# A change to a kernel

A Trainium2 kernel in raw Bass. Each change is traced through the code before it is run; then its result is given, and at the end why.

## The inputs

From the reference program:

~~~python
D_MODEL = 1024
BATCH = 1
SEQ = 512
DEPTH = 1
N_META = 16
GRID_W = 64
Q_BLOCK = 128
ROPE_THETA = 10000.0
MLA_HEADS = 4
Q_LORA = 256
KV_LORA = 128
NOPE_DIM = 128
ROPE_DIM = 64
V_DIM = 128
QK_DIM = NOPE_DIM + ROPE_DIM
GQA_HEADS = 4
GQA_KV_HEADS = 2
GQA_DIM = 128
AXIAL_HALF = GQA_DIM // 2
MLA_WIDTH = MLA_HEADS * V_DIM
GQA_WIDTH = GQA_HEADS * GQA_DIM
MIX_WIDTH = MLA_WIDTH + GQA_WIDTH
IN_SPLITS = (Q_LORA, KV_LORA, ROPE_DIM, GQA_HEADS * GQA_DIM, GQA_KV_HEADS * GQA_DIM, GQA_KV_HEADS * GQA_DIM)
IN_COLS = sum(IN_SPLITS)
IN_OFFSETS = tuple(int(o) for o in np.cumsum(IN_SPLITS)[:-1])
N_EXPERTS = 32
TOP_K = 4
D_FF = D_MODEL
SWIGLU_LIMIT = 7.0
SWIGLU_ALPHA = 1.702
RMS_EPS = 1e-6
LN_EPS = 1e-5
DEEPNORM_ALPHA = (2.0 * DEPTH) ** 0.25
DEEPNORM_BETA = (8.0 * DEPTH) ** -0.25
CHUNK = 64
N_PREV_CHUNKS = 8
BAND = (N_PREV_CHUNKS + 1) * CHUNK
HEAD_DIM = 64
H_A = 8
H_B = 4
V_DIM_B = 2 * HEAD_DIM
W_A = H_A * HEAD_DIM
QK_B = H_B * 2 * HEAD_DIM
REL_CLIP = 128
def setup_inputs(seed=0):
    out = dict(first_inputs(seed))
    for name, value in second_inputs(seed + 1).items():
        if name != "x":
            out[name + "_2"] = value
    return out
def setup_inputs(seed=0):
    import zlib
    import numpy as np
    out = dict(_drawn_inputs(seed))
    spreads = {}
    factors = {'b_router': 3.862,
     'b_gate_up': 8.0,
     'b_down': 5.836,
     'b_gate_2': 6.491,
     'rel_bias_2': 3.876,
     'lambda_q1_2': 8.0,
     'lambda_k1_2': 8.0,
     'lambda_q2_2': 64.0,
     'lambda_k2_2': 51.616,
     'subln_g_2': 5.459,
     'ln1_b_2': 2.712,
     'ln2_b_2': 2.797}
    for name, (base, spread) in spreads.items():
        noise = np.random.default_rng([zlib.crc32(name.encode()), seed]).standard_normal(out[name].shape)
        drawn = base * np.exp(spread * noise) if base else spread * noise
        out[name] = __import__('jax').numpy.asarray(drawn.astype(out[name].dtype))
    for name, factor in factors.items():
        out[name] = (out[name] * factor).astype(out[name].dtype)
    return out
~~~

## The kernel

This version passes the check below. Parts that the changes do not touch are left out, as marked.

~~~python
import math
from contextlib import ExitStack
import concourse.bass as bass
from concourse import mybir
F32 = mybir.dt.float32
I32 = mybir.dt.int32
U32 = mybir.dt.uint32
F32R = mybir.dt.float32r
ALU = mybir.AluOpType
ACT = mybir.ActivationFunctionType
AX = mybir.AxisListType
P = 128
D = 1024
KD = D // P
S = 512
NT = S // P
META = 16
# ... lines 18 to 25 left out
E, TOPK = 32, 4
T = 128
EMBED_ORDER = (4, 0, 1, 2, 3)
XTRA = (S * TOPK - E) // T
ITEMS = E + XTRA
LAST = E - 1
OVER = ITEMS + 1 - LAST
# ... lines 33 to 39 left out
SW = 4096
NW, NH = 3, 2
PIECES = 4
# ... lines 43 to 47 left out
DH = 64
# ... lines 49 to 53 left out
TWO_PI_PARTS = (6.28125, 0.0019350051879882812, 3.0199160695e-07)
CHAINS = {
# ... lines 56 to 62 stand in the diff
    "scores_psum": [("s_psum", 32), ("sa_psum", 32), ("sb_psum", 32)],
    "probs_psum": [("pT_psum", 32), ("pTa_psum", 32), ("pTb_psum", 16)],
# ... lines 65 to 73 left out
    "std_act": [("o_std", 2), ("ob_std", 1)],
    "ln_var": [("ln0_var", 5)] + [(f"ln{n}_var", 4) for n in range(1, 5)],
# ... lines 76 to 82 stand in the diff
    "inv_dve": [("inv", 32), ("inva", 16), ("b_inv", 16)],
# ... lines 84 to 92 stand in the diff
    "added": [("pos_in", 16)],
    "places_dve": [("placed", 4)],
# ... lines 95 to 108 left out
def build(nc, A, out):
    ctx = ExitStack()
    with ctx:
# ... lines 112 to 117 left out
        sem = Sems()
# ... lines 119 to 122 left out
        PS = ctx.enter_context(nc.psum_tensor("PS", [P, 8, 512], F32))
# ... lines 124 to 137 left out
        meta_i = sb("meta_i", [1, 32], I32)
        tl_i = sb("tl_i", [P, ITEMS + 1], I32)
        tl_c = sb("tl_c", [P, 1], I32)
        to_i = sb("to_i", [P, ITEMS + 1], I32)
        to_c = sb("to_c", [P, 1], I32)
        xs = sb("xs", [P, 720])
        ident, permG, permB, triu, ones = (cm[:, i, :] for i in range(5))
        EPS_LN, EPS_1, EPS_2, INV, SGN = (colc[:, i:i + 1] for i in range(5))
        TOKID1, PAD1, PMOD = colc[:, 6:10], colc[:, 10:11], colc[:, 11:12]
        def v(at, *shape, parts=P, of=act):
            n = 1
            for x in shape:
                n *= x
            a = of[0:parts, at:at + n]
            if len(shape) == 2:
                a = a.rearrange("p (a b) -> p a b", a=shape[0])
            if len(shape) == 3:
                a = a.rearrange("p (a b c) -> p a b c", a=shape[0], b=shape[1])
            return a
# ... lines 157 to 190 left out
        H1 = ring[:, 20480:24576].rearrange("p (t d) -> p t d", t=NT)
# ... lines 192 to 195 left out
        RT = 25600
# ... lines 197 to 202 left out
        gate = v(RT + 864, NT, TOPK)
        gsum = v(RT + 880, NT)
        grec = v(RT + 884, NT)
        rankp = v(RT + 888, NT * TOPK)
        slotf = v(RT + 904, NT * TOPK)
        itemf = v(RT + 920, NT * TOPK)
        cntc = v(RT + 936, 1, parts=E)
        xc = v(RT + 937, 1, parts=E)
        prec = v(RT + 938, 1, parts=E)
        xt2 = v(RT + 939, 3, parts=E)
        Fm = v(RT + 942, 32, parts=E)
        last_at = v(RT + 974, 1)
# ... lines 215 to 226 stand in the diff
        iotas = v(11776, P)
        GT = part(5120, NT, P, parts=3 * E)
        Gf3 = part(5744, NT, 3 * E)
        bd3 = part(3072, D, parts=3 * E)
        bd = v(4096, D, parts=3 * E)
# ... lines 232 to 234 left out
        yb = v(3072, D)
        aThi, aTlo = part(4096, 2, 4 * T), part(5120, 2, 4 * T)
        bias2 = part(6144, 2 * D)
        bgu = v(0, 2 * D, parts=2 * E)
        xThi, xTlo = part(8192, KD, T), part(9216, KD, T)
        xg = v(10240, D)
        selall = v(11264, ITEMS + 1)
        sel = part(11312, P)
        slot_gate = v(11440, ITEMS + 1)
# ... lines 244 to 307 left out
        def past(name, value):
            on, base = BASE.get(name, (name, 0))
            return sem[on], base + value
        def signal(name, by=1):
            given[name] = given.get(name, 0) + by
            return sem[BASE.get(name, (name, 0))[0]]
        def latest(name):
            return past(name, given[name])
        def put(name, b):
            on = signal(name)
            where[name, given[name]] = b
            return on
        def bank_of(name, n):
            return PS[:, where[name, n], :]
        @block.tensor
        def _(eng):
# ... lines 324 to 328 left out
            def mm(o, lhsT, rhs, first=True, last=True, **kw):
                return eng.matmul(o, lhsT, rhs, start=first, stop=last, **kw)
# ... lines 331 to 529 left out
            def project(g, t):
                eng.wait_ge(*past("oT_out", NT * g + t + 1))
                rows = slice(t * P, (t + 1) * P)
                for hf in range(2):
                    n, cols = 8 * g + 2 * t + hf, slice(hf * 512, (hf + 1) * 512)
# ... lines 535 to 556 left out
            def take(b, name, value):
                eng.wait_ge(*free[b])
                free[b] = past(name, value)
            def ranks(t):
                b = (5, 3, 4, 5)[t]
                take(b, "first_hot", 2 * t + 1)
                for s_ in range(t + 1):
                    if s_ == t:
                        eng.wait_ge(*past("tile_routed", 3 * t + 3))
                    ins = mm(PS[:, b, 0:E], triu if s_ == t else ones, Mm[:, s_, :], s_ == 0, s_ == t)
                ins.then_inc(put("rank_psum", b), 1)
            ranks(0)
            cur[0] = 0
            turn_tile(NT - 1)
# ... lines 571 to 595 stand in the diff
                eng.wait_ge(*past("token_hot", t + 1))
                for j in range(TOPK):
                    ins = mm(PS[:, 4, 0:2 * E], OHs[:, TOPK * t + j, :], listing[:, TOPK * t + j, :], t + j == 0,
                             t + j == NT + TOPK - 2)
            ins.then_inc(put("list_psum", 4), 1)
            def prefixes():
                eng.wait_ge(*past("extras", 1))
                take(5, "prefix_out", 2)
                mm(PS[:, 5, 0:E + 1], xc.to_broadcast([E, P]), triu[0:E, 0:E + 1])
                mm(PS[0:E, 5, 64:65], triu[0:E, 0:E], xc).then_inc(put("prefix_psum", 5), 1)
            def turn_gates():
                eng.wait_ge(*past("gates_split", 1))
                take(4, "gT_out", 1)
                for t in range(NT):
                    ins = eng.transpose(PS[0:3 * E, 4, t * P:(t + 1) * P], Gf3[:, t, :].bitcast(F32), ident)
                ins.then_inc(put("gT_psum", 4), 1)
            def extras_of():
                eng.wait_ge(*past("extra_of", 1))
# ... lines 614 to 631 stand in the diff
                                        gb[:, hh, :].rearrange("s (m j) -> s j m", j=4)[:, j, :], ident)
                ins.then_inc(sem[f"act_turned{hh}"], 1)
            eng.sem_inc(sem["down_used"], 4)
            def bf3(banks, lhs, c, kk, first, last, place=None, halves=range(2)):
                hi = W1hi[c % CS if place is None else place]
# ... lines 637 to 644 left out
            def base(n):
                t, hf = n // 2, n % 2
                if n == 0:
                    eng.wait_ge(*past("gT_out", 1))
# ... lines 649 to 651 left out
                mm(PS[:, b, :], GT[:, t, :], bd3[:, hf * 512:(hf + 1) * 512]).then_inc(put("base_psum", b), 1)
            def bias(hh, first):
                for n in range(2):
                    cols = slice((2 * hh + n) * 512, (2 * hh + n + 1) * 512)
                    ins = mm(PS[:, 2 * hh + n, :], sel, bias2[:, cols], first, not first)
                return ins
            def first_gate_up():
# ... lines 659 to 661 left out
                for c in range(8):
                    hh = c // 4
                    if c == 4:
                        eng.wait_ge(*past("bias_lo", 2))
# ... lines 666 to 670 left out
                    if c == 3:
                        eng.wait_ge(sem["sel_ready"], 1)
                        eng.wait_ge(*past("bias_lo", 1))
                        eng.wait_ge(*past("bias_padded", 1))
# ... lines 675 to 680 left out
                    if c >= 4:
                        base(2 * c - 8)
# ... lines 683 to 689 stand in the diff
                    eng.wait_ge(sem[f"lin_sat{hh}"], i)
                    eng.wait_ge(sem[f"glu_act{hh}"], i)
                    bias(hh, True)
                    for c in range(4 * hh, 4 * hh + 4):
                        eng.wait_ge(sem["low"], count_high(i, c))
                        for kk in range(2):
# ... lines 696 to 705 stand in the diff
                turn_rows()
            def turn_gated(i, hh):
# ... lines 708 to 710 left out
            def down(i):
                eng.wait_ge(sem["down_free"], i)
                for hh in range(2):
                    eng.wait_ge(sem[f"aT_low{hh}"], i)
                    for c in range(8 + 2 * hh, 10 + 2 * hh):
                        eng.wait_ge(sem["low"], count_high(i, c))
                        for kk in range(2):
                            j = 2 * (c % 2) + kk
                            ins = bf3(4, (aThi[:, hh, j * T:(j + 1) * T], aTlo[:, hh, j * T:(j + 1) * T]), c, kk,
                                      hh == 0 and j == 0, hh == 1 and j == 3)
                        ins.then_inc(sem["down_used"], 1)
                        if c == 10:
                            turn_gated(i, 0)
                turn_gated(i, 1)
            def last_gate_up(i, hh):
                eng.wait_ge(sem[f"lin_sat{hh}"], i)
                eng.wait_ge(sem[f"glu_act{hh}"], i)
                for n in range(2):
                    cols = slice((2 * hh + n) * 512, (2 * hh + n + 1) * 512)
                    mm(PS[:, 2 * hh + n, :], sel, bias2[:, cols], True, False)
                for c in range(4 * hh, 4 * hh + 4):
                    eng.wait_ge(sem["low"], count_last(i, "gate_up", c))
                    for kk in range(2):
                        k = 2 * (c % 4) + kk
                        ins = bf3(2 * hh, (xThi[:, k, :], xTlo[:, k, :]), c, kk, False, k == KD - 1,
                                  place_last("gate_up", c))
# ... lines 737 to 739 left out
                return bf3(4, (aThi[:, hh, j * T:(j + 1) * T], aTlo[:, hh, j * T:(j + 1) * T]), c, kk,
                           hh == 0 and j == 0, hh == 1 and j == 3, place_last(kind, c), **kw)
# ... lines 742 to 752 stand in the diff
            n_extra = eng.value_load(meta_i[0:1, 17:18], min_val=0, max_val=XTRA)
            with eng.Fori(0, XTRA) as o:
                with eng.If(o < n_extra):
                    gate_up(o + LAST)
                    down(o + LAST)
            final = n_extra + LAST
# ... lines 759 to 761 left out
            eng.wait_ge(sem["down_free"], final)
# ... lines 763 to 772 left out
            eng.wait_ge(sem["down_free"], final + 1)
# ... lines 774 to 873 left out
            def scores_a(q):
# ... lines 875 to 879 left out
                for e in range(2):
                    rows = slice(DH * e, DH * (e + 1))
# ... lines 882 to 1064 left out
        def _(eng):
# ... lines 1066 to 1142 left out
            n_extra = eng.value_load(meta_i[0:1, 17:18], min_val=0, max_val=XTRA)
# ... lines 1144 to 1203 left out
        def _(eng):
# ... lines 1205 to 1217 left out
            def centre(n):
                t = EMBED_ORDER[n]
                rows = P if t < NT else META
# ... lines 1221 to 1223 left out
            for n, t in enumerate(EMBED_ORDER):
                rows = P if t < NT else META
# ... lines 1226 to 1359 left out
            eng.wait_ge(*past("mix_psum", 16))
            def gate_exp(t):
                eng.wait_ge(*past("tile_routed", 3 * t + 2))
                A_(gate[:, t, :], v8[:, t, 0:TOPK], ACT.Exp, bias=grec[:, t:t + 1],
                          accum_out=gsum[:, t:t + 1]).then_inc(signal("gate_exp"), 1)
# ... lines 1365 to 1369 left out
            A_(small[:, 44:46], small[:, 42:44], ACT.Exp).then_inc(signal("lam_exp"), 1)
            eng.wait_ge(*past("logits_psum", NT))
            for t in range(NT):
                eng.wait_ge(*past("tile_routed", 3 * t + 3))
                A_(listing[:, TOPK * t:TOPK * (t + 1), 0:E], OH[:, TOPK * t:TOPK * (t + 1), :], ACT.Copy,
                   scale=TOKID1[:, t:t + 1]).then_inc(signal("token_hot"), 1)
            eng.wait_ge(*past("bias_one", 1))
            for hh in range(2):
# ... lines 1378 to 1389 stand in the diff
            def sigmoid(i, hh, again=True):
                eng.wait_ge(sem["gate_up_used"], 8 * i + (4 * hh + 4))
                if again:
                    eng.wait_ge(sem[f"glu_act{hh}"], i)
                gate_up = PS[:, 2 * hh:2 * hh + 2, :].rearrange("s b (m e) -> s b m e", e=2)
                A_(sg[:, hh, :].rearrange("s (b m) -> s b m", b=2), gate_up[:, :, :, 0], ACT.Sigmoid,
                   scale=1.702).then_inc(sem[f"sig_done{hh}"], 1)
            def act_high(i, hh):
                eng.wait_ge(sem[f"act_turned{hh}"], i)
                A_(aThi[:, hh, :], PS[:, 6 + hh, :], ACT.Copy).then_inc(sem[f"aT_high{hh}"], 1)
            def take_product(i):
                eng.wait_ge(sem["down_used"], 4 * i)
                eng.wait_ge(sem["added"], 16 * i - 16)
                A_(yb, PS[:, 4:6, :].rearrange("p a b -> p (a b)"), ACT.Copy,
                   scale=slot_gate[:, bass.ds(i - 2, 1)]).then_inc(sem["down_free"], 1)
            eng.sem_inc(sem["down_free"], 1)
            def item(i, second=False):
                if not second:
                    chunk_high(i, 0)
                chunk_high(i, 1)
                act_high(i, 0)
                chunk_high(i, 2)
                chunk_high(i, 3)
                act_high(i, 1)
                if not second:
                    take_product(i)
                for c in range(4, 8):
                    chunk_high(i, c)
                sigmoid(i, 0)
                for c in range(8, CH):
                    chunk_high(i, c)
                sigmoid(i, 1)
                rows_high(i + 1)
            eng.wait_ge(*past("prefix_psum", 1))
            A_(prefix, bank_of("prefix_psum", 1)[:, 0:E + 1], ACT.Copy).then_inc(signal("prefix_out"), 1)
            A_(prec, bank_of("prefix_psum", 1)[0:E, 64:65], ACT.Copy).then_inc(signal("prefix_out"), 1)
            chunk_high(0, 6, first=True)
            eng.wait_ge(*past("router_in", 80))
            eng.wait_ge(*past("list_psum", 1))
            A_(bd3, bd, ACT.Copy).then_inc(signal("bd_high"), 1)
            eng.wait_ge(*past("gated", 1))
# ... lines 1431 to 1440 stand in the diff
            item(1, second=True)
            with eng.Fori(2, LAST) as i:
                item(i)
            eng.wait_ge(sem["meta_ready"], 1)
            n_extra = eng.value_load(meta_i[0:1, 17:18], min_val=0, max_val=XTRA)
            with eng.Fori(0, XTRA) as o:
                with eng.If(o < n_extra):
                    item(o + LAST)
# ... lines 1449 to 1484 left out
            def split_piece(n, m):
                cols = slice(m * SW // PIECES, (m + 1) * SW // PIECES)
# ... lines 1487 to 1502 left out
            for m in range(PIECES):
                cols = slice(m * SW // PIECES, (m + 1) * SW // PIECES)
# ... lines 1505 to 1645 left out
            for t in range(NT):
                ln_std(4, t + 1, t)
                for hf in range(2):
                    cols = slice(hf * 512, (hf + 1) * 512)
# ... lines 1650 to 1653 left out
        def _(eng):
            ts, tt, stt = eng.tensor_scalar, eng.tensor_tensor, eng.scalar_tensor_tensor
# ... lines 1656 to 1690 left out
            def centring(n):
                t = EMBED_ORDER[n]
                rows = P if t < NT else META
# ... lines 1694 to 1729 left out
            def square(j):
                xs, _, need = job(j)
# ... lines 1732 to 1734 left out
                for m, x in enumerate(xs):
                    w = x.shape[1]
                    tok = tt(sqb[:, j % 2, m * S:m * S + w], x, x, ALU.mult)
                    if m == len(xs) - 1:
                        tok.then_inc(signal("squared"), 1)
            def scale(j):
                xs, gs, _ = job(j)
# ... lines 1742 to 1807 left out
            def take_heads(g, t):
                n, rows = NT * g + t + 1, slice(t * P, (t + 1) * P)
# ... lines 1810 to 1898 left out
            def first_hot(t):
                eng.wait_ge(*past("rank_psum", t + 1))
                eng.tensor_copy(R2[:, t, :], bank_of("rank_psum", t + 1)[:, 0:E]).then_inc(
                    signal("first_hot"), 1)
# ... lines 1903 to 1920 left out
            eng.tensor_reduce(rankp, picked, AX.X, ALU.add).then_inc(signal("dve_step"), 1)
# ... lines 1922 to 1931 left out
            def base(n):
# ... lines 1933 to 1935 left out
                stt(x, x, ALPHA, bank_of("base_psum", n + 1), ALU.mult, ALU.add).then_inc(signal("based"), 1)
            def swiglu(i, hh, again=True):
                eng.wait_ge(sem[f"sig_done{hh}"], i + 1)
                gate_up = PS[:, 2 * hh:2 * hh + 2, :].rearrange("s b (m e) -> s b m e", e=2)
# ... lines 1940 to 1947 left out
                stt(gb[:, hh, :], gb[:, hh, :], GLU_TOP, lb[:, hh, :], ALU.min, ALU.mult).then_inc(
                    sem[f"a_ready{hh}"], 1)
            def act_low(i, hh):
                eng.wait_ge(sem[f"aT_high{hh}"], i)
                tt(aTlo[:, hh, :], PS[:, 6 + hh, :], aThi[:, hh, :].bitcast(F32), ALU.subtract).then_inc(
                    sem[f"aT_low{hh}"], 1)
            def list_items():
                listed = bank_of("list_psum", 1)
                ts(pad, listed[:, 0:LAST], 0.0, PAD1, ALU.is_equal, ALU.mult).then_inc(signal("dve_step"), 1)
                eng.wait_ge(*latest("dve_step"))
# ... lines 1958 to 1964 stand in the diff
                ts(meta_i[0:1, 1:18], of[0:1, 0:17], float(LAST), None, ALU.min).then_inc(signal("over_named"), 1)
                ts(selall[:, LAST:ITEMS], of[:, 0:XTRA + 1], float(LAST), PMOD, ALU.min, ALU.is_equal).then_inc(
# ... lines 1967 to 1989 stand in the diff
                chunk_low(i, 2)
                chunk_low(i, 3)
                act_low(i, 1)
                for c in range(4, 8):
                    chunk_low(i, c)
# ... lines 1995 to 2002 stand in the diff
                chunk_low(0, c)
            swiglu(0, 0, again=False)
# ... lines 2005 to 2010 left out
            eng.wait_ge(*past("lam_exp", 1))
            tt(lamn, small[:, 45:46], small[:, 44:45], ALU.subtract).then_inc(signal("dve_step"), 1)
# ... lines 2013 to 2016 left out
            base(6)
# ... lines 2018 to 2025 stand in the diff
            with eng.Fori(0, XTRA) as o:
                with eng.If(o < n_extra):
                    item(o + LAST)
            final = n_extra + LAST
            def last_low(kind, c):
                eng.wait_ge(sem["high"], count_last(final, kind, c))
                tt(W1lo[c], W1[c], W1hi[place_last(kind, c)].bitcast(F32), ALU.subtract).then_inc(sem["low"], 1)
# ... lines 2033 to 2048 left out
            eng.tensor_copy(place_of, tl_c[:, :]).then_inc(signal("dve_step"), 1)
# ... lines 2050 to 2057 left out
            def split_piece(n, m):
                cols = slice(m * SW // PIECES, (m + 1) * SW // PIECES)
# ... lines 2060 to 2069 left out
            def low_product(n):
                eng.wait_ge(*past("y_hi", n + 1))
                cols = slice(n * 512, (n + 1) * 512)
# ... lines 2073 to 2104 left out
                eng.tensor_reduce(small[:, 32:34], e, AX.X, ALU.max).then_inc(signal("dve_step"), 1)
# ... lines 2106 to 2171 left out
            def heads_low(g, tiles=range(NT)):
                for t in tiles:
                    rows = o2_rows(t, g)
# ... lines 2175 to 2251 left out
        def _(eng):
# ... lines 2253 to 2303 left out
            eng.tensor_copy(maskb, hank.bitcast(I32)).then_inc(signal("pool_step"), 1)
# ... lines 2305 to 2318 left out
            eng.iota(iotas, [[1, P]], base=0, channel_multiplier=0, allow_small_or_imprecise_dtypes=True).then_inc(
                signal("iotas_in"), 1)
            eng.wait_ge(*latest("iotas_in"))
            eng.wait_ge(*past("sines", 2))
# ... lines 2323 to 2328 left out
            ts(selall[:, 0:LAST], iotas[:, 0:LAST], PMOD, None, ALU.is_equal).then_inc(signal("sel_made"), 1)
            eng.wait_ge(*latest("sel_made"))
            eng.tensor_copy(sel, selall[:, 0:1].to_broadcast([P, P])).then_inc(sem["sel_ready"], 1)
            eng.wait_ge(*past("bias_in", 32))
            up = bgu.rearrange("e (m t) -> e m t", t=2)[:, :, 1]
            ts(up, up, 1.0, None, ALU.add).then_inc(signal("bias_one"), 1)
            eng.wait_ge(*latest("bias_one"))
# ... lines 2336 to 2348 stand in the diff
            eng.wait_ge(*latest("pool_step"))
            tt(xc, xt2[:, 0:1], xt2[:, 1:2], ALU.add).then_inc(signal("pool_step"), 1)
            eng.wait_ge(*latest("pool_step"))
            tt(xc, xc, xt2[:, 2:3], ALU.add).then_inc(signal("extras"), 1)
            for t in range(NT):
                eng.wait_ge(*past(f"h1_{t}_out", 16))
            eng.wait_ge(*past("tokens_listed", 1))
            def gather(n):
                eng.sem_inc(sem["pool_passed"], 1)
                eng.tensor_copy(tl_c[:, :], tl_i[:, bass.ds(n, 1)]).then_inc(sem["rows_named"], 1)
                eng.wait_ge(sem["rows_named"], n)
                eng.sem_inc(sem["pool_passed"], 1)
# ... lines 2361 to 2366 stand in the diff
                    sem["sel_ready"], 1)
# ... lines 2368 to 2372 left out
            def count_past():
                eng.wait_ge(*past("prefix_out", 2))
                eng.tensor_copy(Fm[:, 16:17], xc).then_inc(signal("pool_step"), 1)
                tt(prec, prec, xc, ALU.add).then_inc(signal("pool_step"), 1)
                eng.wait_ge(*latest("pool_step"))
                ts(Fm[:, 0:16], iotas[0:E, 0:16], prec, None, ALU.is_ge).then_inc(signal("extra_of"), 1)
                ts(first_item, prefix[:, 0:E], float(LAST), None, ALU.add).then_inc(signal("pool_step"), 1)
                ts(last_at, prefix[:, E:E + 1], float(LAST), None, ALU.add).then_inc(signal("pool_step"), 1)
                eng.wait_ge(*latest("pool_step"))
                ts(first_item[:, LAST:E], first_item[:, LAST:E], last_at, -1.0, ALU.subtract, ALU.add).then_inc(
                    signal("pool_step"), 1)
                ts(beyond, R2, float(T), None, ALU.is_ge).then_inc(signal("pool_step"), 1)
                ts(more_past, R2, float(2 * T), None, ALU.is_ge).then_inc(signal("pool_step"), 1)
                eng.wait_ge(*latest("pool_step"))
                tt(tiles_past, beyond, more_past, ALU.add).then_inc(signal("pool_step"), 1)
# ... lines 2388 to 2390 left out
                tt(tiles_past, tiles_past, more_past, ALU.add).then_inc(signal("pool_step"), 1)
                tt(beyond, beyond, across(first_item), ALU.mult).then_inc(signal("pool_step"), 1)
                eng.wait_ge(*latest("pool_step"))
                tt(beyond, beyond, tiles_past, ALU.add).then_inc(signal("pool_step"), 1)
                ts(more_past, tiles_past, -float(T), None, ALU.mult).then_inc(signal("pool_step"), 1)
                eng.wait_ge(*latest("pool_step"))
                tt(more_past, more_past, R2, ALU.add).then_inc(signal("pool_step"), 1)
                ts(beyond[:, :, 0:LAST], beyond[:, :, 0:LAST], -1.0, None, ALU.add).then_inc(signal("pool_step"), 1)
                ts(beyond[:, :, LAST:E], beyond[:, :, LAST:E], last_at, None, ALU.add).then_inc(signal("pool_step"), 1)
                eng.wait_ge(*latest("pool_step"))
            def pick(x, to):
                for t in range(NT):
                    chosen = slice(TOPK * t, TOPK * (t + 1))
                    tt(picked[:, chosen, :], OH[:, chosen, :], x[:, t:t + 1, :].to_broadcast([P, TOPK, E]),
                       ALU.mult).then_inc(signal("pool_step"), 1)
                eng.wait_ge(*latest("pool_step"))
                n = E // 2
                while n > 1:
                    tt(picked[:, :, 0:n], picked[:, :, 0:n], picked[:, :, n:2 * n], ALU.add).then_inc(
                        signal("pool_step"), 1)
                    eng.wait_ge(*latest("pool_step"))
                    n //= 2
                tt(to.rearrange("p (k o) -> p k o", o=1), picked[:, :, 0:1], picked[:, :, 1:2], ALU.add).then_inc(
# ... lines 2414 to 2442 stand in the diff
                eng.tensor_copy(to_c[:, :], to_i[:, bass.ds(i - 2, 1)]).then_inc(sem["places_named"], 1)
                eng.wait_ge(sem["places_named"], i - 1)
# ... lines 2445 to 2453 stand in the diff
            def item(i):
                next_rows(i)
# ... lines 2456 to 2475 stand in the diff
                with eng.If(o < n_extra):
                    item(o + LAST)
            final = n_extra + LAST
            add_product(final)
            eng.wait_ge(sem["rows_in"], 16 * final)
            eng.sem_inc(sem["pool_passed"], 1)
            eng.tensor_copy(tl_c[:, :], to_i[:, bass.ds(final, 1)]).then_inc(sem["last_named"], 1)
            add_product(final + 1)
# ... lines 2484 to 2524 left out
def constants():
# ... lines 2526 to 2538 left out
    cols = np.zeros((P, 16), f)
# ... lines 2540 to 2542 left out
    cols[rot, 3] = inv[d[rot] % 8]
    cols[rot, 4] = np.where(d[rot] < 8, -1.0, 1.0)
# ... lines 2545 to 2583 left out
~~~

## The check

Each version is built for the chip and then run in the instruction-level simulator with its race detector on. The run must end, and the outputs must be finite and agree with the reference within bounds. A version can fail by a data race, a semaphore race, a deadlock, NaN or inf, wrong values, a read of memory that it has not written, or a refusal by the build. The simulator fills memory that was never written with NaN and refuses most reads of bytes that still belong to an earlier tile.

## Change 1, to the kernel above

~~~diff
--- before.py
+++ after.py
@@ -56,7 +56,7 @@
     "turned_psum": [("hT_psum", 9), ("oT_psum", 8), ("h1T_psum", 8), ("x2T_psum", 8), ("o2T_psum", 8),
                     ("x3T_psum", 8)],
     "product_psum": [("z_psum", 14), ("vg_psum", 5), ("qr_psum", 4), ("qn_psum", 4), ("kn_psum", 8), ("v_psum", 5),
-                     ("mix_psum", 16), ("rank_psum", 4), ("count_psum", 1), ("list_psum", 1),
+                     ("mix_psum", 16), ("rank_psum", 4), ("rows_psum", 2), ("count_psum", 1), ("list_psum", 1),
                      ("prefix_psum", 1), ("gT_psum", 1), ("base_psum", 8), ("extra_psum", 1), ("over_psum", 4), ("va2_psum", 4), ("qa2_psum", 4),
                      ("ka2_psum", 4), ("qb2_psum", 4), ("kb2_psum", 4), ("vb2_psum", 4),
                      ("mix2_psum", 8), ("ff2_psum", 16)],
@@ -76,7 +76,7 @@
     "ln_std": [("ln0_std", 5)] + [(f"ln{n}_std", 4) for n in range(1, 5)],
     "ln_out": [("ln0_out", 4)] + [(f"ln{n}_out", 4) for n in (1, 2, 3)] + [("ln4_out", 8)],
     "ln_gb": [(f"ln{n}_gb", 32) for n in range(5)],
-    "misc_act": [("sines", 2), ("gate_exp", 4), ("lam_exp", 1), ("count_out", 1), ("prefix_out", 2), ("gT_out", 1)],
+    "misc_act": [("sines", 2), ("gate_exp", 4), ("lam_exp", 1), ("rows_out", 2), ("count_out", 1), ("prefix_out", 2), ("gT_out", 1)],
     "partner_dve": [("rope_sin", 14), ("rope2_sin", 8)],
     "max_dve": [("max", 32), ("maxa", 16), ("maxb", 16)],
     "probs_dve": [("pT_out", 64), ("pTa_out", 16), ("pTb_out", 16)],
@@ -84,9 +84,9 @@
     "turned_gains": [("oT_out", 8), ("o2T_lo", 8)],
     "residual_dve": [("mix", 16), ("y_lo", 2), ("summed", 8), ("mix2", 8), ("ff_out", 16)],
     "routing_dve": [("lam_dot", 2), ("tile_routed", 3 * 4), ("based", 8)],
-    "lists_dve": [("first_hot", 8), ("list_hot", 8), ("tokens_listed", 1), ("places_listed", 1), ("gates_listed", 1),
-                  ("over_named", 3), ("over_listed", 3)],
-    "routing_pool": [("sel_made", 1), ("bias_one", 1), ("bias_padded", 1), ("bias_lo", 2), ("extras", 1), ("gated", 1),
+    "lists_dve": [("first_hot", 8), ("list_hot", 8), ("bias_lo", 2), ("gated", 1), ("tokens_listed", 1), ("places_listed", 1),
+                  ("gates_listed", 1), ("over_named", 3), ("over_halved", 1), ("over_summed", 1), ("over_listed", 3)],
+    "routing_pool": [("sel_made", 1), ("bias_one", 1), ("bias_padded", 1), ("extras", 1),
                      ("gates_split", 1), ("bd_low", 1), ("extra_of", 1), ("over_made", 4)],
     "lists_act": [("token_hot", 4), ("bias_hi", 2), ("bd_high", 1), ("gates_high", 2)],
     "biased_dve": [("sa_biased", 16), ("sb_masked", 16)],
@@ -215,12 +215,13 @@
         prefix = v(RT + 976, E + 1)
         R2 = v(11936, NT, E)
         Gf = v(12064, NT, E)
-        over_tok = v(11936, TOPK, 2 * OVER)
+        over_tok = [v(11936 + m * TOPK * 2 * OVER, TOPK, 2 * OVER) for m in range(2)]
         beyond, tiles_past, more_past = xs[:, 512:640].rearrange("p (t e) -> p t e", t=NT), v(RT + 512, NT, E), v(RT + 640, NT, E)
         picked = xs[:, 0:512].rearrange("p (k e) -> p k e", e=E)
         first_item = xs[:, 640:640 + E]
         pad, pad_over = xs[:, 672:672 + LAST], xs[:, 672 + LAST:672 + LAST + OVER]
-        over_hot = xs[:, 0:512].rearrange("p (k s) -> p k s", k=TOPK)
+        over_hot = [x.rearrange("p (k s) -> p k s", k=TOPK) for x in (xs[:, 0:512], v(RT, TOPK * P))]
+        over_half, over_sum = xs[:, 512:512 + 2 * OVER], xs[:, 512 + 2 * OVER:512 + 4 * OVER]
         OH0 = v(R0, NT, P)
         OHs = v(2048, NT * TOPK, P)
         listing = v(5120, NT * TOPK, 2 * E)
@@ -571,25 +572,30 @@
             ranks(1)
             router(NT - 1)
             ranks(2)
-            def first_rows(t):
-                eng.wait_ge(*past("first_hot", 2 * t + 2))
-                rows = H1[:, t, :].rearrange("s (p k) -> s k p", k=KD)
+            def first_rows(hf):
+                take(hf, "rows_out", hf + 1)
+                for t in range(NT):
+                    if hf == 0:
+                        eng.wait_ge(*past("first_hot", 2 * t + 2))
+                    ins = mm(PS[:, hf, :], OH0[:, t, :], H1[:, t, hf * 512:(hf + 1) * 512], t == 0, t == NT - 1)
+                    if hf == 0 and t == 0:
+                        ranks(3)
+                ins.then_inc(put("rows_psum", hf), 1)
+            def turn_rows():
                 for k in range(KD):
-                    b = 6 + k // 4
-                    if t == 0 and k % 4 == 0:
-                        eng.wait_ge(*free[b])
-                    ins = mm(PS[:, b, k % 4 * P:(k % 4 + 1) * P], rows[:, k, :], OH0[:, t, :], t == 0 and k % 4 == 0,
-                             t == NT - 1 and k % 4 == 3, skip_group_check=True)
-                return ins
+                    ins = eng.transpose(PS[:, 6 + k // 4, k % 4 * P:(k % 4 + 1) * P],
+                                        xg.rearrange("s (p k) -> s k p", k=KD)[:, k, :], ident)
+                ins.then_inc(sem["rows_turned"], 1)
             first_rows(0)
             first_rows(1)
-            ranks(3)
-            first_rows(2)
-            first_rows(3).then_inc(sem["rows_turned"], 1)
             take(3, "count_out", 1)
             for t in range(NT):
                 ins = mm(PS[0:E, 3, 0:1], Mm[:, t, :], ones[:, 0:1], t == 0, t == NT - 1)
             ins.then_inc(put("count_psum", 3), 1)
+            for b in (6, 7):
+                eng.wait_ge(*free[b])
+            eng.wait_ge(*past("rows_out", 2))
+            turn_rows()
             take(4, "gates_listed", 1)
             for t in range(NT):
                 eng.wait_ge(*past("list_hot", 2 * t + 2))
@@ -614,18 +620,11 @@
                 take(5, "over_named", 3)
                 mm(PS[:, 5, 0:XTRA + 2], ones[0:E, :], Fm[:, 0:XTRA + 2]).then_inc(put("extra_psum", 5), 1)
             def list_over(t):
-                if t == 0:
-                    take(4, "over_listed", 3)
                 eng.wait_ge(*past("over_made", t + 1))
                 for j in range(TOPK):
-                    ins = mm(PS[:, 4, 0:2 * OVER], over_hot[:, j, :], over_tok[:, j, :], t + j == 0,
-                             t + j == NT + TOPK - 2)
+                    ins = mm(PS[:, 4, 0:2 * OVER], over_hot[t % 2][:, j, :], over_tok[t % 2][:, j, :],
+                             t % 2 + j == 0, t % 2 + j == TOPK)
                 ins.then_inc(put("over_psum", 4), 1)
-            def turn_rows():
-                for k in range(KD):
-                    ins = eng.transpose(PS[:, 6 + k // 4, k % 4 * P:(k % 4 + 1) * P],
-                                        xg.rearrange("s (p k) -> s k p", k=KD)[:, k, :], ident)
-                ins.then_inc(sem["rows_turned"], 1)
             def turn_act(hh):
                 for j in range(4):
                     ins = eng.transpose(PS[:, 6 + hh, j * P:(j + 1) * P],
@@ -683,7 +682,7 @@
                         base(2 * c - 7)
                 eng.wait_ge(sem["rows_in"], 16)
                 turn_rows()
-            def gate_up(i, over=False):
+            def gate_up(i):
                 eng.wait_ge(sem["xT_low"], i + 1)
                 eng.wait_ge(sem["sel_ready"], i + 1)
                 for hh in range(2):
@@ -696,10 +695,12 @@
                             k = 2 * (c % 4) + kk
                             ins = bf3(2 * hh, (xThi[:, k, :], xTlo[:, k, :]), c, kk, False, k == KD - 1)
                         ins.then_inc(sem["gate_up_used"], 1)
-                        if over and c == 0:
+                        if isinstance(i, int) and i == 1 and c == 0:
                             extras_of()
-                        if over and c % 2 == 0:
-                            list_over(c // 2)
+                        if isinstance(i, int) and i > 1 and c == 6:
+                            eng.wait_ge(sem["down_free"], i)
+                            list_over(2 * i - 4)
+                            list_over(2 * i - 3)
                 eng.wait_ge(sem["rows_in"], 16 * i + 16)
                 eng.wait_ge(sem["aT_low0"], i)
                 eng.wait_ge(sem["aT_low1"], i)
@@ -742,11 +743,17 @@
             first_gate_up()
             turn_gated(0, 0)
             turn_gated(0, 1)
-            gate_up(1, over=True)
+            gate_up(1)
             for b in (4, 5):
                 eng.wait_ge(*free[b])
             down(1)
-            with eng.Fori(2, LAST) as i:
+            gate_up(2)
+            eng.wait_ge(*past("over_halved", 1))
+            down(2)
+            gate_up(3)
+            eng.wait_ge(*past("over_summed", 1))
+            down(3)
+            with eng.Fori(4, LAST) as i:
                 gate_up(i)
                 down(i)
             eng.wait_ge(sem["meta_ready"], 1)
@@ -1378,12 +1385,16 @@
                 cols = slice(hh * D, (hh + 1) * D)
                 A_(bias2[0:2 * E, cols], bgu[:, cols], ACT.Copy).then_inc(signal("bias_hi"), 1)
             chunk_high(0, 3, first=True)
-            eng.wait_ge(*past("count_psum", 1))
-            A_(cntc, bank_of("count_psum", 1)[0:E, 0:1], ACT.Copy).then_inc(signal("count_out"), 1)
+            for hf in range(2):
+                eng.wait_ge(*past("rows_psum", hf + 1))
+                A_(xg[:, hf * 512:(hf + 1) * 512], bank_of("rows_psum", hf + 1), ACT.Copy).then_inc(
+                    signal("rows_out"), 1)
             def rows_high(n):
                 eng.wait_ge(sem["rows_turned"], n + 1)
                 A_(xThi.rearrange("p k s -> p (k s)"), PS[:, 6:8, :].rearrange("p a b -> p (a b)"),
                    ACT.Copy).then_inc(sem["xT_high"], 1)
+            eng.wait_ge(*past("count_psum", 1))
+            A_(cntc, bank_of("count_psum", 1)[0:E, 0:1], ACT.Copy).then_inc(signal("count_out"), 1)
             rows_high(0)
             for c in range(4, CS):
                 chunk_high(0, c, first=True)
@@ -1431,10 +1442,10 @@
             for m in (0, 2):
                 A_(Gf3[:, :, m * E:(m + 1) * E], Gf, ACT.Copy).then_inc(signal("gates_high"), 1)
             chunk_high(0, 7, first=True)
+            sigmoid(0, 0, again=False)
             eng.wait_ge(*past("gT_psum", 1))
             A_(GT.rearrange("p a b -> p (a b)"), bank_of("gT_psum", 1)[0:3 * E, :], ACT.Copy).then_inc(
                 signal("gT_out"), 1)
-            sigmoid(0, 0, again=False)
             chunk_high(1, 0)
             sigmoid(0, 1, again=False)
             rows_high(1)
@@ -1958,7 +1969,7 @@
                 stt(to_i[:, 0:LAST], listed[:, 0:LAST], -1.0, pad, ALU.add, ALU.add).then_inc(
                     signal("places_listed"), 1)
                 eng.tensor_copy(slot_gate[:, 0:LAST], listed[:, E:E + LAST]).then_inc(signal("gates_listed"), 1)
-            def list_over():
+            def name_over():
                 eng.wait_ge(*past("extra_psum", 1))
                 of = bank_of("extra_psum", 1)
                 eng.tensor_copy(meta_i[0:1, 0:1], iotas[0:1, LAST - 1:LAST]).then_inc(signal("over_named"), 1)
@@ -1967,23 +1978,39 @@
                     signal("over_named"), 1)
                 eng.wait_ge(*latest("over_named"))
                 eng.sem_inc(sem["meta_ready"], 1)
+            def halve_over():
+                eng.wait_ge(*past("over_psum", 2))
+                eng.tensor_copy(over_half, bank_of("over_psum", 2)[:, 0:2 * OVER]).then_inc(signal("over_halved"), 1)
+            def list_over():
+                cols = slice(LAST, ITEMS + 1)
                 eng.wait_ge(*past("over_psum", NT))
-                listed, cols = bank_of("over_psum", NT), slice(LAST, ITEMS + 1)
-                ts(tl_i[:, cols], listed[:, 0:OVER], -1.0, 0.0, ALU.add, ALU.max).then_inc(signal("over_listed"), 1)
-                ts(pad_over, listed[:, 0:OVER], 0.0, PAD1, ALU.is_equal, ALU.mult).then_inc(signal("dve_step"), 1)
+                tt(over_sum, bank_of("over_psum", NT)[:, 0:2 * OVER], over_half, ALU.add).then_inc(
+                    signal("over_summed"), 1)
+                eng.wait_ge(*latest("over_summed"))
+                ts(tl_i[:, cols], over_sum[:, 0:OVER], -1.0, 0.0, ALU.add, ALU.max).then_inc(signal("over_listed"), 1)
+                ts(pad_over, over_sum[:, 0:OVER], 0.0, PAD1, ALU.is_equal, ALU.mult).then_inc(signal("dve_step"), 1)
                 eng.wait_ge(*latest("dve_step"))
-                stt(to_i[:, cols], listed[:, 0:OVER], -1.0, pad_over, ALU.add, ALU.add).then_inc(
+                stt(to_i[:, cols], over_sum[:, 0:OVER], -1.0, pad_over, ALU.add, ALU.add).then_inc(
                     signal("over_listed"), 1)
-                eng.tensor_copy(slot_gate[:, cols], listed[:, OVER:2 * OVER]).then_inc(signal("over_listed"), 1)
+                eng.tensor_copy(slot_gate[:, cols], over_sum[:, OVER:2 * OVER]).then_inc(signal("over_listed"), 1)
+            for hh in range(2):
+                cols = slice(hh * D, (hh + 1) * D)
+                eng.wait_ge(*past("bias_hi", hh + 1))
+                eng.wait_ge(*past("bias_one", 1))
+                tt(bias2[0:E, cols], bgu[0:E, cols], bias2[0:E, cols].bitcast(F32), ALU.subtract).then_inc(
+                    signal("bias_lo"), 1)
             rows_low(0)
+            eng.wait_ge(*past("list_hot", 2 * NT))
+            eng.tensor_reduce(Gf, listing.rearrange("p (t k) c -> p t k c", k=TOPK)[:, :, :, E:2 * E].rearrange(
+                "p t k e -> p t e k"), AX.X, ALU.add).then_inc(signal("gated"), 1)
             eng.wait_ge(*past("list_psum", 1))
             ts(tl_i[:, 0:LAST], bank_of("list_psum", 1)[:, 0:LAST], -1.0, 0.0, ALU.add, ALU.max).then_inc(
                 signal("tokens_listed"), 1)
             for c in range(1, 4):
                 chunk_low(0, c)
             list_items()
-            def item(i, second=False):
-                if not second:
+            def item(i, then=None):
+                if then is not name_over:
                     chunk_low(i, 0)
                 chunk_low(i, 1)
                 act_low(i, 0)
@@ -1995,8 +2022,8 @@
                 swiglu(i, 0)
                 for c in range(8, CH):
                     chunk_low(i, c)
-                if second:
-                    list_over()
+                if then:
+                    then()
                 swiglu(i, 1)
                 rows_low(i + 1)
             for c in range(4, 6):
@@ -2018,8 +2045,10 @@
             base(7)
             swiglu(0, 1, again=False)
             rows_low(1)
-            item(1, second=True)
-            with eng.Fori(2, LAST) as i:
+            item(1, name_over)
+            item(2, halve_over)
+            item(3, list_over)
+            with eng.Fori(4, LAST) as i:
                 item(i)
             eng.wait_ge(sem["meta_ready"], 1)
             n_extra = eng.value_load(meta_i[0:1, 17:18], min_val=0, max_val=XTRA)
@@ -2336,13 +2365,6 @@
             eng.wait_ge(*past("logits_psum", NT))
             eng.wait_ge(*past("first_hot", 2 * NT))
             eng.memset(bias2[2 * E:P, :].bitcast(F32), 0.0).then_inc(signal("bias_padded"), 1)
-            for hh in range(2):
-                cols = slice(hh * D, (hh + 1) * D)
-                eng.wait_ge(*past("bias_hi", hh + 1))
-                if hh == 0:
-                    eng.wait_ge(*latest("bias_padded"))
-                tt(bias2[0:E, cols], bgu[0:E, cols], bias2[0:E, cols].bitcast(F32), ALU.subtract).then_inc(
-                    signal("bias_lo"), 1)
             eng.wait_ge(*past("count_out", 1))
             for m in range(3):
                 ts(xt2[:, m:m + 1], cntc, float(T * (m + 1)), None, ALU.is_gt).then_inc(signal("pool_step"), 1)
@@ -2361,6 +2383,9 @@
                 eng.indirect_dma_start(out=xg, out_offset=None, in_=h1_d,
                                        in_offset=bass.IndirectOffsetOnAxis(ap=tl_c[:, 0:1], axis=0)
                                        ).then_inc(sem["rows_in"], 16)
+            def next_rows(i):
+                eng.wait_ge(sem["rows_turned"], i + 1)
+                gather(i + 1)
             def select(n):
                 eng.sem_inc(sem["pool_passed"], 1)
                 eng.tensor_copy(sel, selall[:, bass.ds(n, 1)].to_broadcast([P, P])).then_inc(
@@ -2414,29 +2439,24 @@
                     signal("pool_step"), 1)
                 eng.wait_ge(*latest("pool_step"))
             def over_table(t):
-                if t:
-                    eng.wait_ge(*past("over_psum", t))
+                if t > 1:
+                    eng.wait_ge(*past("over_psum", t - 1))
+                hot, tok = over_hot[t % 2], over_tok[t % 2]
                 for k in range(TOPK):
                     n = TOPK * t + k
-                    ts(over_hot[:, k, :], iotas, slotf[:, n:n + 1], None, ALU.is_equal).then_inc(signal("pool_step"), 1)
-                    ts(over_tok[:, k, 0:OVER], iotas[:, LAST:ITEMS + 1], itemf[:, n:n + 1], TOKID1[:, t:t + 1],
+                    ts(hot[:, k, :], iotas, slotf[:, n:n + 1], None, ALU.is_equal).then_inc(signal("pool_step"), 1)
+                    ts(tok[:, k, 0:OVER], iotas[:, LAST:ITEMS + 1], itemf[:, n:n + 1], TOKID1[:, t:t + 1],
                        ALU.is_equal, ALU.mult).then_inc(signal("pool_step"), 1)
-                    ins = ts(over_tok[:, k, OVER:], iotas[:, LAST:ITEMS + 1], itemf[:, n:n + 1], gate[:, t, k:k + 1],
+                    ins = ts(tok[:, k, OVER:], iotas[:, LAST:ITEMS + 1], itemf[:, n:n + 1], gate[:, t, k:k + 1],
                              ALU.is_equal, ALU.mult)
                     ins.then_inc(*((signal("pool_step"), 1) if k < TOPK - 1 else (signal("over_made"), 1)))
-            gather(1)
-            by_pick = listing.rearrange("p (t k) c -> p t k c", k=TOPK)[:, :, :, E:2 * E]
-            eng.wait_ge(*past("list_hot", 2 * NT))
-            tt(Gf, by_pick[:, :, 0, :], by_pick[:, :, 1, :], ALU.add).then_inc(signal("pool_step"), 1)
-            for k in (2, 3):
-                eng.wait_ge(*latest("pool_step"))
-                tt(Gf, Gf, by_pick[:, :, k, :], ALU.add).then_inc(signal("pool_step" if k == 2 else "gated"), 1)
+            next_rows(0)
+            eng.wait_ge(*past("gated", 1))
             eng.wait_ge(*past("gates_high", 2))
             tt(Gf3[:, :, E:2 * E], Gf, Gf3[:, :, 0:E].bitcast(F32), ALU.subtract).then_inc(signal("gates_split"), 1)
             eng.wait_ge(*past("bd_high", 1))
             tt(bd3[0:E, :], bd[0:E, :], bd3[0:E, :].bitcast(F32), ALU.subtract).then_inc(signal("bd_low"), 1)
             count_past()
-            pick(beyond, itemf)
             def add_product(i):
                 eng.wait_ge(sem["down_free"], i)
                 eng.sem_inc(sem["pool_passed"], 1)
@@ -2445,9 +2465,6 @@
                 eng.sem_inc(sem["pool_passed"], 1)
                 eng.indirect_dma_start(out=acc_d, out_offset=bass.IndirectOffsetOnAxis(ap=to_c[:, 0:1], axis=0),
                                        in_=yb, in_offset=None, compute_op=ALU.add).then_inc(sem["added"], 16)
-            def next_rows(i):
-                eng.wait_ge(sem["rows_turned"], i + 1)
-                gather(i + 1)
             def next_select(i):
                 eng.wait_ge(sem["gate_up_used"], 8 * i + 5)
                 select(i + 1)
@@ -2456,20 +2473,28 @@
                 add_product(i)
                 next_select(i)
             next_select(0)
-            pick(more_past, slotf)
-            over_table(0)
+            next_rows(1)
             for t in range(NT):
                 eng.wait_ge(*past("based", 2 * t + 2))
                 eng.dma_start(acc_d[t * P:(t + 1) * P, :], H1[:, t, :]).then_inc(signal("sums_begun", 16), 16)
             eng.dma_start(acc_d[S:S + T, :], H1[:, 0, :]).then_inc(signal("sums_begun", 16), 16)
-            next_rows(1)
-            for t in range(1, NT):
-                over_table(t)
+            pick(beyond, itemf)
             next_select(1)
+            pick(more_past, slotf)
+            over_table(0)
             eng.wait_ge(*past("places_listed", 1))
+            eng.wait_ge(*past("sums_begun", 80))
+            next_rows(2)
+            add_product(2)
+            over_table(1)
+            next_select(2)
+            over_table(2)
+            next_rows(3)
+            add_product(3)
+            over_table(3)
+            next_select(3)
             eng.wait_ge(*past("over_listed", 3))
-            eng.wait_ge(*past("sums_begun", 80))
-            with eng.Fori(2, LAST) as i:
+            with eng.Fori(4, LAST) as i:
                 item(i)
             n_extra = eng.value_load(meta_i[0:1, 17:18], min_val=0, max_val=XTRA)
             with eng.Fori(0, XTRA) as o:
~~~

### Trace

1. Hunks in order.
 - CHAINS: `rows_psum` 2 after `rank_psum`; `rows_out` 2 before `count_out`; `bias_lo`, `gated` move from the Pool chain to `lists_dve`; `over_halved`, `over_summed` join it.
 - Buffers: two `over_tok`, two `over_hot` (the second at `RT`), `over_half`/`over_sum` in `xs`.
 - PE: `first_rows(hf)` gathers rows into banks 0/1, `ranks(3)` runs inside it, then `turn_rows()` transposes `xg`. `list_over` splits into two bank-4 groups, in `gate_up(2)` and `gate_up(3)`.
 - ACT: copies rows into `xg`; `sigmoid(0, 0)` moves ahead of `gT_out`.
 - DVE: takes `bias_lo` and `gated`; `name_over`, `halve_over`, `list_over` ride on items 1, 2, 3.
 - Pool: loses those two; items 2 and 3 are unrolled.

2. Sizes. XTRA = 2016//128 = 15, ITEMS = 47, LAST = 31, OVER = 17, 2*OVER = 34. `over_tok` spans 11936..12072 and 12072..12208. It covers R2 (11936..12064) and Gf (12064..12192). `over_half` is xs[512:546], `over_sum` xs[546:580], inside `beyond` (512..640); `pad_over` ends at 720. What else lies in 12192..12208 and RT..RT+512 is in left-out lines.

3. Are chain orders the issue orders?
 - PE: ranks 0, 1, 2; `first_rows(0)` issues `ranks(3)` and then rows 1; rows 2, count, list, prefix, gT, base, extra, over.
 - ACT: `lam_exp`, rows_out ×2, count_out, prefix_out, gT_out.
 - DVE: first_hot, list_hot, bias_lo, gated, tokens_listed, places, gates, over_named ×3, over_halved, over_summed, over_listed.
 - Pool: bias_padded, extras, gates_split, bd_low, extra_of, over_made.
 All agree with the lists.

4. Can `first_rows(0)` hang? At t = 0 it needs first_hot 2, then `ranks(3)` issues rank_psum 4, which DVE needs for first_hot 8; t = 3 then proceeds. The interleaved group is in bank 5, so bank 0's has_written bits survive. The product OH0ᵀ·H1 is [slot, 512] per bank, exactly one bank. `turn_rows` picks d = 8p + k, as the old `rows[:, k, :]` did.

5. Is `xg` ordered? ACT writes it after `rows_psum`, PE reads after `past("rows_out", 2)`, and Pool's first gather is now `next_rows(0)`, which waits `rows_turned` 1. Banks 0/1 are drained by the same rows_out wait before PE reaches gate_up. The count matmul precedes that wait, so ACT's `count_psum` wait is met. R0, the place of OH0, is left out, so overlap with `xg` at 10240..11264 cannot be tested.

6. Removed Pool bias block: its waits were bias_hi and bias_padded. DVE waits `bias_hi` and `bias_one`; the padded partitions 64..127 are disjoint from 0..31, and PE waits `bias_padded` separately. Does the earlier `sigmoid(0, 0)` overwrite `bgu` before the second bias_lo? ACT first waits `past("gated", 1)`, which follows both bias_lo increments in DVE's queue. It closes. Nor does the move block PE: gate_up_used 4 follows c = 3, while gT_out is first needed by `base(0)` at c = 4.

7. `gated`: the DVE reduce reads listing[:, :, :, 32:64] as (t, e, k), three free dims, and writes [P, 4, 32] fp32. It waits list_hot 8. ACT overwrites listing's space with Gf3 only after `gated`, and after `list_psum`. `rows_low(0)` ahead of it needs only `rows_high(0)`, earlier on ACT.

8. Bank 4 over list. After gate_up(1), PE waits free[4] and free[5] (over_named 3), then down(1). In gate_up(2) after c = 6, down_free ≥ 2 means `take_product(2)` has read banks 4/5. The group starts at t%2+j = 0 and stops at 1+3 = 4 = TOPK. `halve_over` reads at over_psum 2, and PE waits `over_halved` before down(2). Then gate_up(3) waits down_free 3, list_over(2), (3); `over_summed` precedes down(3). The PSUM rule the Trainium skill gives on the PSUM page, that any two engines must stay apart per bank × quadrant, holds by these waits.

9. Pool trips.
 - `next_rows(1)` waits rows_turned 2 (end of first_gate_up). `next_select(1)` waits gate_up_used 13 and raises sel_ready to 3, which gate_up(2) needs.
 - over_table(0); next_rows(2) waits rows_turned 3 (end of gate_up(1)); add_product(2) waits down_free 2, which needs only down(1); over_table(1). PE at c = 6 then gets over_made 2.
 - next_select(2) waits 21, reached at c = 4. over_table(2) waits over_psum 1. next_rows(3) waits rows_turned 4, after list_over(1).
 - add_product(3) waits down_free 3, hence over_halved. over_table(3) waits over_psum 2 and precedes next_select(3), which waits 29; so gate_up(3) gets over_made 4.
 The loop then starts at 4 with gathers 1..4, products 2, 3 and selects 1..4 done: no gap, no repeat. `sums_begun` 80 is waited before the first add.

10. DVE at item 2: chunk lows 8..11 precede `halve_over`. If the split reuses slots modulo CS (apparently 6), chunk 11 needs chunk 5 used, before PE stops after c = 6. Low 7 is already done. No cycle shows.

11. Is `over_half` read safely by the same engine? The skill's VectorE page warns that a queue alone does not make read-after-write safe. DVE waits over_psum 4, which PE issues after waiting `over_halved`. `over_sum` is closed by `latest("over_summed")`. The add has one PSUM input and one SBUF input, which is legal.

12. Overlays: Pool's `pick` ends on waits before over_table(0). Gf was read for gates_split, long complete through PE and gT before over_tok[1]. Buffer 0 is rewritten at t = 2 only after over_psum 1, and buffer 1 at t = 3 after 2.

13. Does dropping PE's over_listed wait expose slot_gate or tl_i? Pool waits `past("over_listed", 3)` before its loop. On ACT, `act_high(4, 1)` needs act_turned1 4, which by the printed call order is the turn of item 3's gated product, made by `swiglu(3, 1)`, which follows over_listed on DVE. Take_product(4) comes after that.

14. No fault follows from the printed lines. The riskiest access is bank 4's reuse between products, closed by `eng.wait_ge(sem["down_free"], i)` and the over_halved/over_summed waits. The remaining doubt is the unseen layout around R0, RT and 12192..12208. The forecast is a pass.

Verdict before the run: it passes the check (chance of passing: 81 in 100).

### Result

The version passed the check. It also gave the right result on a Trainium2 chip.

## Why change 1 passed

A near version failed with a data race:

~~~text
RaceCondition: Single-core race (core 0)
READ(tl_c) without proper synchronization with prior op WRITE(tl_c) which is Pool instruction #323, but this READ is only synchronized with Pool instructions through #321.
Prior Instruction I-11904 :  PL TensorCopy out=[dt.int32@tl_c_set:[[1, 128], [1, 1]]] in=[dt.int32@tl_i_set:R[Pool_tmp_11907][[48, 128], [1, 1]]]  update:S[rows_named]++1
[cut]
~~~

From that version to this one:

~~~diff
--- before.py
+++ after.py
@@ -2493,15 +2493,7 @@
             add_product(3)
             over_table(3)
+            next_select(3)
             eng.wait_ge(*past("over_listed", 3))
-            next_select(3)
             with eng.Fori(4, LAST) as i:
-                item(i)
-            n_extra = eng.value_load(meta_i[0:1, 17:18], min_val=0, max_val=XTRA)
-            with eng.Fori(0, XTRA) as o:
-                with eng.If(o < n_extra):
-                    item(o + LAST)
-            final = n_extra + LAST
-            add_product(final)
-            with eng.Fori(2, LAST) as i:
                 item(i)
             n_extra = eng.value_load(meta_i[0:1, 17:18], min_val=0, max_val=XTRA)
~~~

It holds because Pool's hand-run trips and its loop number each gather exactly once. `gather(n)` copies into `tl_c`, adds 1 to `rows_named` and then runs `eng.wait_ge(sem["rows_named"], n)`. That wait proves the copy has landed only if this is the n-th gather. `next_rows(0)` to `next_rows(3)` make gathers 1 to 4, and `with eng.Fori(4, LAST) as i:` starts at gather 5, so value and count agree on every trip.

The near version ran that loop, the extra items and `add_product(final)`, and then a second `with eng.Fori(2, LAST) as i:`. Its first trip is gather 3 again, when `rows_named` already stands at 31 or more, so the wait is met by old increments. The message names the unprotected write: a Pool copy from `tl_i` into `tl_c` with `rows_named` update. The reading instruction is cut; likely it is the `indirect_dma_start` in `gather`, and likely in the replayed loop. The rule comes from the code's counting and the message.

The other difference, `next_select(3)` after the `over_listed` wait, is not the cause: `gate_up(3)` needs `sel_ready` 4, which `next_select(2)` gives.

Bank 4 is the other risk. PE waits `down_free` before each half list, and `over_halved` or `over_summed` before the next `down`.

The trace in hindsight. The forecast was right. Step 9 decided it: "gathers 1..4, products 2, 3 and selects 1..4 done: no gap, no repeat". It never quoted the `rows_named` wait that makes a repeat a race, but the count is the one that matters. 

Steps resting on unseen lines: step 6 on where `gate_up_used` is raised in `first_gate_up`; step 10 on the guess that `CS` is "apparently 6"; step 13 on the body of `turn_gated`. Steps 2 and 5 left the bytes near `R0`, `RT` and 12192..12208 open. The pass shows no fault there in the simulator, and the separate chip run gave the right result. How the near version behaves on a chip is not run.

To carry over. When the first trips of a loop are unrolled and the waits use the trip number as a semaphore value, check that the unrolled calls and the loop's start cover each number exactly once, since a repeated number waits on increments already made.
